# A change to a kernel

A Trainium2 kernel in raw Bass. Each change is traced through the code before it is run; then its result is given, and at the end why.

## The inputs

From the reference program:

~~~python
D_MODEL = 1024
BATCH = 1
SEQ = 512
DEPTH = 1
HEAD_DIM = 64
N_ATTN_HEADS = 8
N_KV_GROUPS = 2
HEADS_PER_GROUP = N_ATTN_HEADS // N_KV_GROUPS
ATTN_WIDTH = N_ATTN_HEADS * HEAD_DIM
CONV_WIDTH = D_MODEL - ATTN_WIDTH
KV_WIDTH = N_KV_GROUPS * HEAD_DIM
N_BRANCH = 3
CMP_BLOCK = 32
CMP_STRIDE = 16
CMP_HIDDEN = 4 * HEAD_DIM
SEL_BLOCK = 64
SEL_TOPK = 16
WINDOW = 512
Q_BLOCK = 128
CONV_K = 3
D_FF = 4 * D_MODEL
IN_WIDTH = ATTN_WIDTH + 6 * KV_WIDTH + N_BRANCH * N_ATTN_HEADS + 3 * CONV_WIDTH
EPS = 1e-6
NEG = -1e30
FORCE_BONUS = 1e4
CHUNK = 64
N_MOD = 6
M_HEADS = 4
M_QK_DIM = 128
M_V_DIM = 256
M_QK_WIDTH = M_HEADS * M_QK_DIM
M_V_WIDTH = M_HEADS * M_V_DIM
CONV_WIDTH_2 = 4
A_HEADS = 8
Q_LORA = 384
KV_LORA = 256
QK_NOPE = 128
QK_ROPE = 64
V_HEAD = 128
A_V_WIDTH = A_HEADS * V_HEAD
ROPE_THETA = 10000.0
N_BRANCHES = 2
IN_SIZES = (M_QK_WIDTH, M_QK_WIDTH, M_V_WIDTH, M_V_WIDTH, M_HEADS, M_HEADS,
            Q_LORA, KV_LORA, QK_ROPE, N_BRANCHES * D_MODEL)
def setup_inputs(seed=0):
    out = dict(first_inputs(seed))
    for name, value in second_inputs(seed + 1).items():
        if name != "x":
            out[name + "_2"] = value
    return out
def setup_inputs(seed=0):
    import zlib
    import numpy as np
    out = dict(_drawn_inputs(seed))
    spreads = {}
    factors = {'g_q': 7.37,
     'g_k': 8.0,
     'b_cmp1': 8.0,
     'b_cmp2': 7.417,
     'g_out': 3.832,
     'g_ffn_norm': 3.667,
     'mod_b_2': 4.92,
     'norm1_g_2': 8.0,
     'conv_w_2': 2.841,
     'conv_b_2': 200.0,
     'igate_b_2': 200.0,
     'fgate_b_2': 7.639,
     'q_norm_g_2': 8.0,
     'kv_norm_g_2': 8.0,
     'w_uq_2': 4.741,
     'norm2_g_2': 7.352,
     'b_group_2': 7.872,
     'b_router_2': 26.764,
     'final_norm_g_2': 21.048}
    for name, (base, spread) in spreads.items():
        noise = np.random.default_rng([zlib.crc32(name.encode()), seed]).standard_normal(out[name].shape)
        drawn = base * np.exp(spread * noise) if base else spread * noise
        out[name] = __import__('jax').numpy.asarray(drawn.astype(out[name].dtype))
    for name, factor in factors.items():
        out[name] = (out[name] * factor).astype(out[name].dtype)
    return out
~~~

## The kernel

This version passes the check below. Parts that the changes do not touch are left out, as marked.

~~~python
from contextlib import ExitStack
import concourse.bass as bass
import numpy as np
from concourse import mybir
F32 = mybir.dt.float32
F32R = mybir.dt.float32r
I32 = mybir.dt.int32
ALU = mybir.AluOpType
ACT = mybir.ActivationFunctionType
AX = mybir.AxisListType
P = 128
T = 512
D = 1024
NT = T // P
KT = D // P
PC = 256
PIECE = KT * PC
# ... lines 18 to 35 left out
NE = 32
NEG_ = 4
EG = NE // NEG_
BS = 64
OVER = 16
NBLK = NE + OVER
AHEAD = 4
WE = 3 * PIECE
NSLOT = 6
WS = 4
# ... lines 46 to 63 left out
    at, out = 0, {}
# ... lines 65 to 69 left out
PAR = columns([("g_mix", 8), ("g_ffn", 8), ("g_out", 8), ("g_q", 1), ("g_k", 3), ("b_cmp1", 4), ("pe", 32),
               ("conv_w", 12), ("w_cmp2", 256), ("b_cmp2", 128), ("c", 8), ("mod_b", 48)])
PAR2 = columns([("g_1", 8), ("g_2", 8), ("conv_w2", 32), ("conv_b2", 8), ("g_cq", 3), ("g_ckv", 2), ("b_if", 8), ("b_gr", 36)])
TAB3 = columns([("dec", 32), ("iota", NBLK), ("thr", 8), ("tok", 2 * NT), ("iota_r", BS), ("iota_b", NBLK + 2), ("final_g", D)])
TAB3_N = TAB3["final_g"][0]
SMW = columns([("gl", KT * 24)])
SMW2 = columns([("if", KT * 8), ("gr", KT * 36)])
TAB2 = columns([("cos", NT * 32), ("sin", NT * 32), ("causal", T), ("chunk", T)])
CON = columns([("ident", P), ("tri", P), ("one", 1), ("mhalf", 1)])
# ... lines 79 to 81 left out
def plan_groups():
# ... lines 83 to 110 left out
                g += [("mod", m, "v")]
                m += 1
# ... lines 113 to 119 stand in the diff
    g += [("crow", h, "v") for h in range(MH)]
    g += [("vm", t, "a") for t in range(8)]
# ... lines 122 to 134 left out
    g += [("yaT", i, "v") for i in range(8)]
    for j in range(4):
# ... lines 137 to 146 stand in the diff
GRING = 3
def last_groups():
# ... lines 149 to 178 left out
def build(nc, x, wp, par_d, con_d, smw_d, bias_d, par2_d, smw2_d, tab2_d, tab3_d, wexp, out):
    with ExitStack() as ctx:
        def sb(name, n, dt=F32):
            return ctx.enter_context(nc.sbuf_tensor(name, [P, n], dt))
        sems = {}
        def S(name):
            if name not in sems:
                sems[name] = ctx.enter_context(nc.semaphore(name))
            return sems[name]
        X = sb("X", NT * D)
        raw = sb("raw", 2 * PIECE)
        par = sb("par", PAR["_"][1])
        con = sb("con", CON["_"][1])
        smh, sml = sb("smh", SMW2["_"][1], F32R), sb("sml", SMW2["_"][1], F32R)
        st = sb("st", 384)
# ... lines 194 to 199 stand in the diff
                return dense.enter_context(nc.sbuf_tensor(name, [P, n], dt))
            wh, wl = part("wh", 2 * PIECE), part("wl", 2 * PIECE)
# ... lines 202 to 204 left out
        dn_h, gu_h, dn_l = sb("dn_h", PIECE), sb("gu_h", 2 * PIECE), sb("dn_l", PIECE)
        gu_y, dn_y = sb("gu_y", 2 * PIECE), [sb(f"dn_y{i}", PIECE) for i in range(2)]
        smw = arena[:, 0:SMW["_"][1]]
        smw2 = arena[:, 0:SMW2["_"][1]]
        x_spill = nc.dram_tensor("x_spill", (P, NT * D), F32).ap()
        Xv = X[:, :].rearrange("p (t n) -> p t n", t=NT)
        def AR(a, n):
            return arena[:, a:a + n]
        def cols(t, table, name):
            a, b = table[name]
            return t[:, a:b]
        ident = cols(con, CON, "ident")
        one = cols(con, CON, "one")
# ... lines 218 to 222 left out
        Oat = Zq
# ... lines 224 to 230 stand in the diff
        pTc = csv.rearrange("p (r n) -> p r n", r=2)
# ... lines 232 to 259 left out
        Hhv, Hlv = (t[:, :].rearrange("p (k n) -> p k n", k=KT) for t in (Hh, Hl))
# ... lines 261 to 266 left out
        def small(n):
            nst[0] += n
            assert nst[0] <= 384
            return st[:, nst[0] - n:nst[0]]
# ... lines 271 to 288 left out
        modv = modc.rearrange("p (m k) -> p m k", m=6)
        nst[0] = 64
        ss2, ms2, rstd2 = small(NT), small(NT), small(NT)
        aff1, aff2 = small(KT), small(KT)
# ... lines 293 to 297 left out
        cc_ = small(16).rearrange("p (t n) -> p t n", t=NT)
        nm, emn, den, rr = small(16), small(16), small(16), small(16)
# ... lines 300 to 305 stand in the diff
        To = AR(4096, 4096).rearrange("p (t n) -> p t n", t=NT)
# ... lines 307 to 334 left out
        g1row = AR(4096, 1024)
# ... lines 336 to 342 stand in the diff
        g2row = AR(13312, 512)
        yb = AR(13824, D).rearrange("p (u n) -> p u n", u=2)
        tab3 = AR(14848, TAB3_N)
        at = [14848 + TAB3_N]
        final_g = gu_w[0][:, 0:D]
        def AT(n):
            at[0] += n
            assert at[0] <= 18560
            return AR(at[0] - n, n)
        def v3(n):
            return AT(NT * n).rearrange("p (t n) -> p t n", t=NT)
        Lg, gsh, gex, okey = v3(36), v3(4), v3(4), v3(4)
        oh_g, insh, key8, oh1, oh2, d2 = v3(4), v3(8), v3(8), v3(8), v3(8), v3(8)
# ... lines 356 to 362 stand in the diff
        ps64 = AT(32)
        own64 = AT(32)
        cmpe = AT(OVER)
        bexpf = AT(OVER)
        dst_r, dst_b = AT(8), AT(8)
        dst_ri = AT(8).bitcast(I32)
        place = AR(12288, 8 * BS).rearrange("p (c n) -> p c n", c=8)
        block_tok = AR(12288 + 8 * BS, 8 * (NBLK + 2)).rearrange("p (c n) -> p c n", c=8)
# ... lines 371 to 377 stand in the diff
        idxc, idxp = AT(WS).bitcast(I32), AT(WS).bitcast(I32)
        nblkf = AT(1)
        nblk_i = AT(1).bitcast(I32)
        actf = AT(2 * P).rearrange("p (u n) -> p u n", u=2)
        tanhg, acth = (raw[BS:P, n:n + 512].rearrange("p (u n) -> p u n", u=2) for n in (0, 512))
        xg = raw[:, :].rearrange("p (u n) -> p u n", u=WS)
# ... lines 384 to 386 left out
        SA = [ctx.enter_context(nc.psum_tensor(f"SA{i}", [P, 512], F32)) for i in range(2)]
        PB = [ctx.enter_context(nc.psum_tensor(f"PB{i}", [P, 512], F32)) for i in range(2)]
        OB = ctx.enter_context(nc.psum_tensor("OB", [P, 512], F32))
        SPL = {p: n for n, p in enumerate(split_pieces())}
        ORDER = all_pieces()
        def wait_group(eng, what, i):
            eng.wait_ge(S("group_filled"), GIDX[what, i] + 1)
            return G[GIDX[what, i] % GRING]
        def free_group(ins, what, i):
            ins.then_inc(S("bank_freed_" + GROUPS[GIDX[what, i]][2]), 1)
        def wait_freed(eng, what, i):
            e, n = freed_count(GIDX[what, i])
            eng.wait_ge(S("bank_freed_" + e), n)
# ... lines 400 to 436 left out
        def _(sp):
            def expert_gu(b):
                sp.dma_start(wgu[b % NSLOT], wexp[b, :, 0:2 * PIECE]).then_inc(S(f"gu_loaded{b % NSLOT}"), 16)
            def expert_dn(b):
                sp.dma_start(wdn[b % NSLOT], wexp[b, :, 2 * PIECE:WE]).then_inc(S(f"down_loaded{b % NSLOT}"), 16)
# ... lines 442 to 446 left out
            for n, p in enumerate(ORDER):
# ... lines 448 to 459 left out
                slot, loaded, _ = raw_slot(p)
                sp.dma_start(slot, wp[n]).then_inc(loaded, 16)
# ... lines 462 to 469 stand in the diff
                if p == ("vm", 0):
# ... lines 471 to 481 left out
                if p == ("wout", 0):
                    sp.wait_ge(S("values_summed"), A0 + len(aunits))
                    sp.dma_start(X[:, :], x_spill).then_inc(S("x_back"), 16)
                if n == 1:
                    sp.wait_ge(S("sml_done"), 1)
                    sp.dma_start(AR(0, BIAS["_"][1]), bias_d).then_inc(S("bias_loaded"), 16)
            wait_freed(sp, "ba", 7)
            sp.dma_start(tab3, tab3_d[:, 0:TAB3_N]).then_inc(S("tab3_loaded"), 16)
            expert_gu(1)
            expert_dn(1)
            expert_dn(2)
# ... lines 493 to 509 stand in the diff
                sp.wait_ge(S("y_ready"), b + 1)
                expert_dn(b + NSLOT)
            sp.wait_ge(S("bexp_ready"), 1)
            blocks = sp.value_load(nblk_i[0:1, :], min_val=0, max_val=OVER)
            with sp.Fori(0, OVER // WS) as i:
                for v in range(WS):
                    with sp.If(WS * i + v < blocks):
                        e = sp.value_load(bexp_i[0:1, bass.ds(WS * i + v, 1)], min_val=0, max_val=NE - 1)
                        s, _ = over_slot(v)
                        sp.wait_ge(S("up_ready"), NE - WS + WS * i + v + 1)
                        sp.dma_start(wgu[s].rearrange("p (o n) -> p o n", o=1),
                                     wexp[bass.ds(e, 1), :, 0:2 * PIECE].rearrange("o p n -> p o n")).then_inc(S(f"gu_loaded{s}"), 16)
                        sp.wait_ge(S("y_ready"), NE - WS + WS * i + v + 1)
# ... lines 523 to 534 left out
        def _(pool):
            c = [0]
            def own(ins):
                c[0] += 1
                ins.then_inc(S("pool_step"), 1)
                pool.wait_ge(S("pool_step"), c[0])
# ... lines 541 to 548 left out
            sp_list = split_pieces()
# ... lines 550 to 554 left out
            pool.tensor_tensor(sml[:, 0:SMW["_"][1]], smw, smh[:, 0:SMW["_"][1]].bitcast(F32), ALU.subtract).then_inc(S("sml_done"), 1)
# ... lines 556 to 579 left out
            pool.wait_ge(S("ss_x"), 2)
            pool.wait_ge(S("ss_last"), 2)
            rstd_of(rstd, ms, ss, NT, D).then_inc(S("rstd_x"), 1)
# ... lines 583 to 585 left out
            pool.wait_ge(S("ss_x"), 3)
# ... lines 587 to 593 stand in the diff
            low(sp_list[NC3])
# ... lines 595 to 598 left out
            for p in sp_list[NC3 + 1:]:
                low(p)
# ... lines 601 to 609 stand in the diff
                pool.indirect_dma_start(xg[0:BS, v, :], None, xn_rows, bass.IndirectOffsetOnAxis(ap=index, axis=0),
                                        bounds_check=T - 1, oob_is_err=False).then_inc(S(f"xg_loaded{v}"), 16)
            def scatter(u, index):
                pool.indirect_dma_start(y_rows, bass.IndirectOffsetOnAxis(ap=index, axis=0), yb[:, u, :], None,
                                        bounds_check=4 * T - 1, oob_is_err=False).then_inc(S(f"y_stored{u}"), 16)
# ... lines 615 to 623 left out
            pool.wait_ge(S("bexp_ready"), 1)
# ... lines 625 to 648 left out
        def _(act):
            c = [0]
            def own(ins):
                c[0] += 1
                ins.then_inc(S("act_step"), 1)
                act.wait_ge(S("act_step"), c[0])
            sp_list = split_pieces()
            def high(s):
                if s >= len(sp_list):
                    return
                if s >= 2:
                    wait_used(act, sp_list[s - 2])
                act.activation(wh[:, split_slot(s)], wait_raw(act, sp_list[s]), ACT.Copy).then_inc(S("high_split"), 1)
            def squares(n, junk, sums, updates):
                for t in range(NT - 1):
                    if n == 0:
                        act.wait_ge(S(f"x_loaded{t}"), 16)
                    elif t % 2 == 0:
                        wait_freed(act, *updates[t // 2])
                    ins = act.activation(junk[:, t, :], Xv[:, t, :], ACT.Square, accum_out=sums[:, t:t + 1])
                ins.then_inc(S("ss_x"), 1)
            def norm_rows(n, dst, factor):
                act.wait_ge(S("rstd_x"), n + 1)
                for t in (1, 2):
                    act.activation(dst[:, t, :], Xv[:, t, :], ACT.Copy, scale=factor[:, t:t + 1]).then_inc(S("rows_normed"), 1)
# ... lines 674 to 736 left out
            def unit(u):
# ... lines 738 to 740 left out
                act.activation(SP[:, u % 2, 0:nk], SP[:, u % 2, 0:nk], ACT.Exp, scale=-1.0, bias=nmax[:, u % 2:u % 2 + 1],
                               accum_out=rsum[:, ((u // 8) % 2) * 8 + h:((u // 8) % 2) * 8 + h + 1]).then_inc(S("probs_ready"), 1)
# ... lines 743 to 781 left out
            for r in range(FQ):
                for j in range(4):
                    high(s)
                    s += 1
                    for f in range(2):
# ... lines 787 to 794 left out
                        act.activation(Yhv[:, 2 * j + f, :], frelu[:, i % 2, :], ACT.Square).then_inc(S("ffn_high"), 1)
# ... lines 796 to 798 left out
            NB1 = len(first_pieces()) + len(ffn_pieces())
# ... lines 800 to 807 stand in the diff
                act.activation(Hhv[:, f, :], b[:, :], ACT.Identity, scale=aff1[:, f:f + 1], bias=modv[:, 0, f:f + 1]).then_inc(S("h2_high"), 1)
            for i in range(8):
# ... lines 810 to 818 left out
                if i >= 1:
                    act.wait_ge(S("conv2_done"), i)
                    act.activation(cth[:, (i - 1) % 2, :], cacc[:, (i - 1) % 2, :], ACT.Tanh, scale=0.5).then_inc(S("conv2_tanh"), 1)
# ... lines 822 to 899 left out
            def aunit(u):
# ... lines 901 to 903 left out
                act.activation(SP3[:, u % 2, 0:nk], SP3[:, u % 2, 0:nk], ACT.Exp, scale=-1.0, bias=nmax2[:, u % 2:u % 2 + 1],
                               accum_out=rsum2[:, (q % 2) * 8 + h:(q % 2) * 8 + h + 1]).then_inc(S("probs_ready"), 1)
            for t in range(len(aunits) + 4):
                if t < len(aunits):
                    aunit(t)
                if t >= 11 and (t - 11) % 8 == 0:
                    q = (t - 11) // 8
                    for i in range(2):
                        b = wait_group(act, "yaT", 2 * q + i)
                        act.activation(Yhv[:, 4 * i:4 * i + 4, q * P:(q + 1) * P], b[:, :].rearrange("p (f n) -> p f n", f=4), ACT.Copy).then_inc(S("yaT_high"), 1)
# ... lines 914 to 924 left out
            for f in range(KT):
                act.wait_ge(S("merged_done"), f + 1)
                act.activation(Hhv[:, f, :], merged[:, f, :], ACT.Copy).then_inc(S("merged_high"), 1)
# ... lines 928 to 945 stand in the diff
            act.activation(e2, m2, ACT.Exp).then_inc(S("second_exp"), 1)
            def turned_copy(b):
# ... lines 948 to 950 left out
                act.activation(actf[:, b % 2, :], AB[b % 2][:, 0:2 * BS], ACT.Copy).then_inc(S("act_copied"), 1)
            for b in range(NE):
# ... lines 953 to 957 left out
                act.activation(tanhg[:, b % 2, :], GU[b % 2][0:BS, 0:256], ACT.Tanh, scale=0.5).then_inc(S("tanh_ready"), 1)
# ... lines 959 to 975 left out
        def _(dve):
            c = [0]
            def own(ins):
                c[0] += 1
                ins.then_inc(S("dve_step"), 1)
                dve.wait_ge(S("dve_step"), c[0])
            def square_last(dst, sums, *update):
                if update:
                    wait_freed(dve, *update)
                else:
                    for t in (0, NT - 1):
                        dve.wait_ge(S(f"x_loaded{t}"), 16)
                dve.tensor_tensor_reduce(dst[:, NT - 1, :], Xv[:, NT - 1, :], Xv[:, NT - 1, :], 1.0, 0.0, ALU.mult, ALU.add,
                                         sums[:, NT - 1:NT]).then_inc(S("ss_last"), 1)
            def norm_rows(n, dst, factor):
                dve.wait_ge(S("rstd_x"), n + 1)
                for t in (0, 3):
                    dve.tensor_scalar(dst[:, t, :], Xv[:, t, :], factor[:, t:t + 1], None, ALU.mult).then_inc(S("rows_normed"), 1)
# ... lines 994 to 1287 left out
                        m += 1
# ... lines 1289 to 1295 stand in the diff
            dve.wait_ge(S("aff_ready"), 1)
            norm_rows(2, hraw2, rstd2)
# ... lines 1298 to 1306 left out
            b = wait_group(dve, "ifT", 0)
            free_group(dve.tensor_tensor(ifr, b[:, 0:32].rearrange("p (t n) -> p t n", t=NT),
                                         cols(par, PAR2, "b_if").unsqueeze(1).to_broadcast([P, NT, 8]), ALU.add), "ifT", 0)
            wait_freed(dve, "ifT", 0)
# ... lines 1311 to 1316 stand in the diff
                dve.wait_ge(S("conv2_tanh"), i + 1)
# ... lines 1318 to 1421 left out
            for t in range(NT):
                b = wait_group(dve, "qr", t)
                bx = b[:, :].rearrange("p (h n) -> p h n", h=8)
                dst = qrr[:, t, :].rearrange("p (h n) -> p h n", h=8)
# ... lines 1426 to 1472 left out
            def merged_low(f):
                dve.wait_ge(S("merged_high"), f + 1)
                dve.tensor_tensor(Hlv[:, f, :], merged[:, f, :], Hhv[:, f, :].bitcast(F32), ALU.subtract).then_inc(S("merged_low"), 1)
            for i in range(8):
# ... lines 1477 to 1483 left out
                wait_freed(dve, "ba", i)
# ... lines 1485 to 1525 stand in the diff
            first_of(oh_g, okey, gsh, 4)
            own(dve.tensor_tensor(ing4.rearrange("p (t e g) -> p t e g", t=NT, e=EG), Lg[:, :, 4:36].rearrange("p t (g e) -> p t e g", g=NEG_),
# ... lines 1528 to 1533 left out
            dve.tensor_reduce(m2.unsqueeze(2), d2, AX.X, ALU.max).then_inc(S("second_ready"), 1)
            dve.wait_ge(S("second_ready"), 1)
            own(dve.tensor_tensor(d2, d2, bc(m2, EG), ALU.subtract))
# ... lines 1537 to 1576 stand in the diff
            own(dve.tensor_tensor(Sl, Sl, Tmp, ALU.add))
            own(dve.tensor_tensor(Sl, Sl, ps64.unsqueeze(1).to_broadcast([P, NT, 32]), ALU.add))
# ... lines 1579 to 1587 left out
            own(dve.tensor_tensor(block_tok, block_tok, second.unsqueeze(2).to_broadcast([P, 8, NBLK + 2]), ALU.mult))
# ... lines 1589 to 1601 stand in the diff
                dve.wait_ge(S("xt_ready"), b + 1)
                dve.tensor_tensor(xgT[:, u, :, :], XT[u][:, :].rearrange("p (k n) -> p k n", k=KT), a2b, ALU.mult).then_inc(S("xt_scaled"), 1)
                dve.wait_ge(S("xt_scaled"), b + 1)
                dve.tensor_tensor(xgT[:, u, :, :], xgT[:, u, :, :], s2b, ALU.add).then_inc(S("xgT_ready"), 1)
            def gated(b, u):
                dve.wait_ge(S("tanh_ready"), b + 1)
                dve.scalar_tensor_tensor(acth[:, u, :], tanhg[:, u, :], 1.0, GU[u][0:BS, 0:256], ALU.add, ALU.mult).then_inc(S("tanh_free"), 1)
                dve.wait_ge(S("tanh_free"), b + 1)
                dve.tensor_tensor(acth[:, u, :], acth[:, u, :], GU[u][BS:2 * BS, 0:256], ALU.mult).then_inc(S("act_whole"), 1)
# ... lines 1611 to 1649 left out
        def _(pe):
            done = [0]
            def group(what, i):
                n = GIDX[what, i]
                assert n == done[0], (what, i, n, done[0])
                done[0] += 1
                if n >= GRING:
                    e, k = freed_count(n - GRING)
                    pe.wait_ge(S("bank_freed_" + e), k)
                return G[n % GRING]
            def filled(ins):
                ins.then_inc(S("group_filled"), 1)
# ... lines 1662 to 1670 left out
            def rows(what, p, act=None, kts=range(KT), names=None, ready=None):
                h, l = act or (Hhv, Hlv)
                a, b = (w.rearrange("p (k n) -> p k n", n=PC) for w in weights(p))
                for tp in range(2):
                    bank = group(what, names[tp] if names else tp)
                    for j in range(2):
                        t = 2 * tp + j
                        for k in kts:
                            if ready is not None and tp == j == 0:
                                pe.wait_ge(S("ffn_sq"), ready + k + 1)
                            ins = split3(bank[:, j * PC:(j + 1) * PC], (h[:, k, t * P:(t + 1) * P], l[:, k, t * P:(t + 1) * P]),
                                         (a[:, k, :], b[:, k, :]), k == kts[0], k == kts[-1])
                    filled(ins)
            def transposes(what, i, srcs, width=P, parts=P):
                bank = group(what, i)
                for j, s in enumerate(srcs):
                    ins = pe.transpose(bank[:, j * width:(j + 1) * width] if parts == P else bank[:, j * parts:(j + 1) * parts], s, ident[0:parts, 0:parts])
                filled(ins)
# ... lines 1689 to 1693 left out
            def narrow(what, lo, n, source):
                bank = group(what, 0)
                a, b = (w[:, lo:lo + KT * n].rearrange("p (k n) -> p k n", k=KT) for w in (smh, sml))
                for k in range(KT):
                    wait_freed(pe, source, k)
                    ins = split3(bank[0:n, :], (a[:, k, :], b[:, k, :]), (Hhv[:, k, :], Hlv[:, k, :]), k == 0, k == KT - 1)
                filled(ins)
            def narrow_turned(what, src, n):
                wait_freed(pe, what, 0)
                bank = group(what + "T", 0)
                for t in range(NT):
                    ins = pe.transpose(bank[:, t * n:(t + 1) * n], src[:, t * P:(t + 1) * P], ident[0:n, 0:n])
                filled(ins)
# ... lines 1707 to 1799 left out
            def turned(u):
                ty, q, h = units[u]
                pe.wait_ge(S("probs_ready"), u + 1)
                if u >= 2:
                    pe.wait_ge(S("pt_copied"), u - 1)
                for k in range(q + 1):
                    ins = pe.transpose(PB[u % 2][:, k * P:(k + 1) * P], SP[:, u % 2, k * P:(k + 1) * P], ident)
                ins.then_inc(S("probs_transposed"), 1)
# ... lines 1808 to 1897 left out
            pe.wait_ge(S("sml_done"), 2)
# ... lines 1899 to 1909 left out
            for j in range(4):
# ... lines 1911 to 1916 stand in the diff
            tri = cols(con, CON, "tri")
# ... lines 1918 to 1955 left out
            def c3_third(t):
# ... lines 1957 to 1963 left out
                for jj, k in steps[(0, 6, 11)[part]:(6, 11, 16)[part]]:
                    tt = 2 * tp + jj
# ... lines 1966 to 2000 left out
            for i in range(8):
                t, half = divmod(i, 2)
# ... lines 2003 to 2053 left out
            for i in range(2):
                bank = group("g1r", i)
# ... lines 2056 to 2083 stand in the diff
            pe.matmul(bank[:, 0:32], nbc[0:32, :].to_broadcast([32, P]), triex[0:32, :], start=True, stop=True)
# ... lines 2085 to 2100 stand in the diff
                    for j in range(2):
                        ins = pe.matmul(GU[u][BS * j:BS * j + BS, 0:256], xgT[:, u, k, :], wg[:, j, k, :], start=k == 0, stop=k == KT - 1)
# ... lines 2103 to 2115 left out
            def act_turned(u, first):
                for f in range(2):
                    args = AB[u][:, f * BS:(f + 1) * BS], acth[:, u, f * P:(f + 1) * P], ident[BS:P, BS:P]
# ... lines 2119 to 2124 stand in the diff
                act_turned(b % 2, pe.transpose)
                if b + 3 < NE + 2:
                    rows_of(b + 3)
                pe.wait_ge(S(f"down_loaded{b % NSLOT}"), slot_count(b))
# ... lines 2129 to 2132 left out
            def rows_of(b):
                pe.wait_ge(S(f"xg_loaded{b % AHEAD}"), xg_count(b))
# ... lines 2135 to 2186 left out
    second = {"qk": 0, "vm": 1024, "om": 2048, "gm": 3784, "ga": 4808}
# ... lines 2188 to 2220 left out
    par = [_col(inp[n][0]) for n in ("g_mix_norm", "g_ffn_norm", "g_out")]
# ... lines 2222 to 2233 left out
    con = [np.eye(P), np.triu(np.ones((P, P))), np.ones((P, 1)), np.full((P, 1), -0.5)]
# ... lines 2235 to 2237 left out
    tok = np.arange(T).reshape(NT, P).T
# ... lines 2239 to 2246 left out
    bias = [a.reshape(P, -1) for a in (alibi, cmpb, seen)]
# ... lines 2248 to 2252 left out
    par, par2 = _parameters(inputs)
    con, bias, tab2 = _constants()
    dense, w_in_2 = _kxn(inputs["w_in"][0][:, 1280:1304]), inputs["w_in_2"][0]
    route = np.concatenate([inputs["w_group_2"][0], inputs["w_router_2"][0]], 1)
    tab3 = np.concatenate([_rows(np.arange(32, 0, -1)), _rows(np.arange(NBLK)), _rows(BS * np.arange(8) + 1),
                           np.arange(T).reshape(NT, P).T, np.arange(T).reshape(NT, P).T, _rows(np.arange(BS)),
                           _rows(BS * np.arange(NBLK + 2)), _rows(inputs["final_norm_g_2"])], 1, dtype=np.float32)
# ... lines 2260 to 2278 left out
~~~

## The check

Each version is built for the chip and then run in the instruction-level simulator with its race detector on. The run must end, and the outputs must be finite and agree with the reference within bounds. A version can fail by a data race, a semaphore race, a deadlock, NaN or inf, wrong values, a read of memory that it has not written, or a refusal by the build. The simulator fills memory that was never written with NaN and refuses most reads of bytes that still belong to an earlier tile. The race detector takes semaphore waits and drains, with what follows from them, as order. Queue order serves between TensorE's matmuls and transposes, except in the row-tile case below; on another engine it does not order a compute instruction's write after an earlier compute instruction's read, whatever the distance. It also counts as data races, when nothing orders them, two engines on one PSUM bank and 32-partition quadrant, reads included; two matmuls from different row tiles of one tiling mode into one bank and quadrant; and two Pool instructions in which different Q7 cores both read or both write the same 16 partitions, the cores being counted from each operand's start partition. A wait on an engine's compute instruction covers its earlier compute instructions. Most reads of SBUF or PSUM bytes last written under another tensor's name are refused, padding included.

## Change 1, to the kernel above

~~~diff
--- before.py
+++ after.py
@@ -113,7 +113,7 @@
     g += [("h2", f, "v") for f in range(KT)]
     g += [("if", 0, "v")]
     g += [("qk", f, "a") for f in range(2)]
-    g += [("ifT", 0, "v")]
+    g += [("ifT", 0, "v"), ("lb", 0, "v")]
     g += [("qk", f, "a") for f in range(2, 8)]
     g += [("om", t, "a") for t in range(8)]
     g += [("cum", 0, "v")]
@@ -137,10 +137,11 @@
         g += [("ga", 2 * j + f, "a") for f in range(2)]
         g += [("ba", 2 * j + f, "v") for f in range(2)]
     g += [("g1r", i, "a") for i in range(2)]
+    g += [("g2r", i, "a") for i in range(2)]
     g += [("wout", i, "v") for i in range(8)]
-    g += [("g2r", i, "a") for i in range(2)]
-    g += [("h3", f, "v") for f in range(KT)]
-    g += [("gr", 0, "v"), ("grT", 0, "v"), ("cnt", 0, "v"), ("rank", 0, "v"), ("pstart", 0, "v"), ("bexp", 0, "v"), ("slots", 0, "v")]
+    g += [("xT", n, "v" if n in (5, 7) else "a") for n in range(2 * NT)]
+    g += [("gr", 0, "v"), ("grT", 0, "v")]
+    g += [("cnt", 0, "v"), ("rank", 0, "v"), ("pstart", 0, "v"), ("slots", 0, "v")]
     return g
 GROUPS = plan_groups()
 GIDX = {(w, i): n for n, (w, i, _) in enumerate(GROUPS)}
@@ -194,6 +195,9 @@
         with ExitStack() as early:
             early.enter_context(nc.sbuf_tensor("below_keys", [P, 12416], F32))
             keys = early.enter_context(nc.sbuf_tensor("keys", [P, 4096], F32R))
+        with ExitStack() as late:
+            late.enter_context(nc.sbuf_tensor("below_route", [P, 13824], F32))
+            route = late.enter_context(nc.sbuf_tensor("route", [P, 258], F32R))
         arena = sb("arena", 18560)
         with ExitStack() as dense:
             def part(name, n, dt=F32R):
@@ -224,7 +228,6 @@
         Zk = AR(7296, 2048).rearrange("p (t n) -> p t n", t=NT)
         gl_rows = AR(10368, 512)[0:24, :]
         if_rows = AR(17536, 512)[0:8, :]
-        gr_rows = AR(12288, 512)[0:36, :]
         Zv = AR(9344, 1024).rearrange("p (t s n) -> p t s n", t=NT, s=2)
         cpre = AR(16512, 512)[0:62, :]
         csv, cpv = gu_y[:, 2048:3072], gu_y[:, 3072:4096]
@@ -300,6 +303,10 @@
         ssc, msc, rsc = small(8), small(8), small(8)
         xpad_done = small(1)
         ssc_done = small(1)
+        lbias = small(36)
+        wgr = par[:, 160:160 + KT * 36].rearrange("p (k n) -> p k n", k=KT)
+        xT = gu_h[:, :].rearrange("p (k n) -> p k n", k=KT)
+        gr_rows = AR(12288, 256)
         rsum2, nmax2, rinv = small(16), small(2), small(16)
         hraw2 = AR(8192, 4096).rearrange("p (t n) -> p t n", t=NT)
         qkT = AR(0, 4096).rearrange("p (f n) -> p f n", f=8)
@@ -336,7 +343,8 @@
         wtmp = AR(5120, 1024).rearrange("p (r n) -> p r n", r=2)
         xn_rows = nc.dram_tensor("xn_rows", (T, D), F32).ap()
         y_rows = nc.dram_tensor("y_rows", (2 * T * 2, D // 2), F32).ap()
-        hraw3 = AR(0, 4096).rearrange("p (t n) -> p t n", t=NT)
+        xn = raw[:, :].rearrange("p (t n) -> p t n", t=NT)
+        tri_r, one_r, Aa = route[:, 0:P], route[:, P:P + 2], route[:, P + 2:2 * P + 2].rearrange("p (t n) -> p t n", t=NT)
         wgu = [AR(3 * PIECE, 2 * PIECE), gu_y[:, :], gu_w[0][:, :], gu_w[1][:, :], AR(PIECE, 2 * PIECE), gu_h[:, :]]
         wdn = [AR(5 * PIECE, PIECE), dn_y[0][:, :], dn_y[1][:, :], AR(0, PIECE), dn_h[:, :], dn_l[:, :]]
         xgT = AR(12288, 1024).rearrange("p (u k n) -> p u k n", u=2, k=KT)
@@ -356,7 +364,7 @@
         gmx, gsum, pg, km, m1, m2, e2, w1c, w2c = (AT(NT) for _ in range(9))
         slots = AT(8)
         ing4 = AT(NT * 32)
-        A1, A2, Aa, Sl, Tmp = v3(32), v3(32), v3(32), v3(32), v3(32)
+        A1, A2, Sl, Tmp = v3(32), v3(32), v3(32), v3(32)
         cntc, nbc, pend = AT(1), AT(1), AT(1)
         nb8 = AT(8)
         triex = AT(32)
@@ -371,7 +379,7 @@
         bexp_i = AT(OVER).bitcast(I32)
         slot_i = AT(NBLK + AHEAD).bitcast(I32)
         pair_i = AT(NBLK + AHEAD).bitcast(I32)
-        pair_f, none_f, slot_f = (AT(NBLK + AHEAD) for _ in range(3))
+        slot_f = AT(NBLK + AHEAD)
         second = AT(8)
         half_of = AT(1)
         dst_i = AT(8).bitcast(I32)
@@ -462,8 +470,8 @@
                 if p == ("qk", 0):
                     wait_freed(sp, "mod", MOD_PIECES - 1)
                     wait_group(sp, "down", 0)
-                    sp.dma_start(par[:, 0:PAR2["_"][1]], par2_d).then_inc(S("par2_loaded"), 16)
-                    sp.dma_start(smw2, smw2_d).then_inc(S("smw2_loaded"), 16)
+                    sp.dma_start(par[:, 0:PAR2["_"][1]], par2_d).then_inc(S("second_tables_loaded"), 16)
+                    sp.dma_start(smw2, smw2_d).then_inc(S("second_tables_loaded"), 16)
                 if p == ("om", 0):
                     sp.wait_ge(S("rows_normed"), 3 * NT)
                     sp.dma_start(x_spill, X[:, :]).then_inc(S("x_spilled"), 16)
@@ -493,17 +501,14 @@
             wait_group(sp, "wout", 7)
             expert_gu(2)
             expert_gu(3)
-            sp.wait_ge(S("rows_normed"), 4 * NT)
-            sp.dma_start(xn_rows.rearrange("(t p) n -> p t n", p=P), hraw3).then_inc(S("xn_stored"), 16)
-            sp.wait_ge(S("xn_stored"), 16)
-            wait_group(sp, "h3", KT - 1)
             wait_freed(sp, "wout", 7)
             expert_gu(4)
-            expert_dn(3)
+            sp.wait_ge(S("rows_normed"), 4 * NT)
+            sp.dma_start(xn_rows.rearrange("(t p) n -> p t n", p=P), xn).then_inc(S("xn_stored"), 16)
+            for b in range(3, NSLOT):
+                expert_dn(b)
             wait_group(sp, "gr", 0)
-            expert_dn(4)
             expert_gu(5)
-            expert_dn(5)
             for b in range(NE - NSLOT):
                 sp.wait_ge(S("up_ready"), b + 1)
                 expert_gu(b + NSLOT)
@@ -587,7 +592,7 @@
             pool.wait_ge(S("ss_last"), 3)
             rstd_of(rstd2, ms2, ss2, NT, D).then_inc(S("rstd_x"), 1)
             pool.wait_ge(S("smh_done"), 2)
-            pool.tensor_tensor(sml[:, :], smw2, smh[:, :].bitcast(F32), ALU.subtract).then_inc(S("sml_done"), 1)
+            pool.tensor_tensor(sml[:, 0:SMW2["gr"][0]], smw2[:, 0:SMW2["gr"][0]], smh[:, 0:SMW2["gr"][0]].bitcast(F32), ALU.subtract).then_inc(S("sml_done"), 1)
             NC3 = NB1 + 15
             for p in sp_list[NB1:NC3]:
                 low(p)
@@ -601,9 +606,6 @@
             pool.wait_ge(S("ss_x"), 4)
             pool.wait_ge(S("ss_last"), 4)
             rstd_of(rstd2, ms2, ss2, NT, D).then_inc(S("rstd_x"), 1)
-            pool.wait_ge(S("high_split"), len(sp_list))
-            pool.memset(xg[0:BS, :, :], 0.0).then_inc(S("xg_zeroed"), 1)
-            pool.wait_ge(S("xg_zeroed"), 1)
             pool.wait_ge(S("slot_idx_ready"), 1)
             pool.wait_ge(S("xn_stored"), 16)
             def gather(v, index):
@@ -800,8 +802,8 @@
             assert s == NB1 + 1
             squares(2, hraw2, ss2, [("down", 30), ("down", 31)])
             norm_rows(2, hraw2, rstd2)
-            act.wait_ge(S("smw2_loaded"), 16)
-            act.activation(smh[:, :], smw2, ACT.Copy).then_inc(S("smh_done"), 1)
+            act.wait_ge(S("second_tables_loaded"), 32)
+            act.activation(smh[:, 0:SMW2["gr"][0]], smw2[:, 0:SMW2["gr"][0]], ACT.Copy).then_inc(S("smh_done"), 1)
             act.wait_ge(S("aff_ready"), 1)
             for f in range(KT):
                 b = wait_group(act, "h2", f)
@@ -928,18 +930,27 @@
             for i in range(2):
                 b = wait_group(act, "g1r", i)
                 free_group(act.activation(g1row[:, i * 512:(i + 1) * 512], b[:, :], ACT.Copy, scale=0.5), "g1r", i)
-            while s < len(sp_list):
-                high(s)
-                s += 1
-            squares(3, hraw3, ss2, [("wout", 6), ("wout", 7)])
             for i in range(2):
                 b = wait_group(act, "g2r", i)
                 r = slice(BS * i, BS * i + BS)
                 free_group(act.activation(g2row[r, :], b[r, :], ACT.Copy, scale=0.5), "g2r", i)
-            norm_rows(3, hraw3, rstd2)
-            for f in range(KT):
-                b = wait_group(act, "h3", f)
-                act.activation(Hhv[:, f, :], b[:, :], ACT.Identity, scale=aff2[:, f:f + 1], bias=modv[:, 3, f:f + 1]).then_inc(S("h3_high"), 1)
+            while s < len(sp_list):
+                high(s)
+                s += 1
+            def turned(n):
+                t, half = divmod(n, 2)
+                b = wait_group(act, "xT", n)
+                free_group(act.activation(xT[:, 4 * half:4 * half + 4, t * P:(t + 1) * P], b[:, :].rearrange("p (f n) -> p f n", f=4), ACT.Copy), "xT", n)
+            wait_freed(act, "wout", 6)
+            for t in range(2):
+                act.activation(xn[:, t, :], Xv[:, t, :], ACT.Square, accum_out=ss2[:, t:t + 1])
+            for n in range(5):
+                turned(n)
+            act.activation(xn[:, 2, :], Xv[:, 2, :], ACT.Square, accum_out=ss2[:, 2:3]).then_inc(S("ss_x"), 1)
+            turned(6)
+            act.wait_ge(S("rstd_x"), 4)
+            for t in range(NT):
+                act.activation(xn[:, t, :], Xv[:, t, :], ACT.Copy, scale=rstd2[:, t:t + 1]).then_inc(S("rows_normed"), 1)
             act.wait_ge(S("group_shifted"), 1)
             act.activation(gex, gsh, ACT.Exp).then_inc(S("group_exp"), 1)
             act.wait_ge(S("second_ready"), 1)
@@ -1289,7 +1300,7 @@
             square_last(hraw2, ss2, "down", 31)
             dve.wait_ge(S("ffn_high"), 32)
             own(dve.memset(xpad, 0.0))
-            dve.wait_ge(S("par2_loaded"), 16)
+            dve.wait_ge(S("second_tables_loaded"), 32)
             wait_freed(dve, "mod", MOD_PIECES - 1)
             own(dve.scalar_tensor_tensor(aff1, modv[:, 1, :], 1.0, cols(par, PAR2, "g_1"), ALU.add, ALU.mult))
             dve.scalar_tensor_tensor(aff2, modv[:, 4, :], 1.0, cols(par, PAR2, "g_2"), ALU.add, ALU.mult).then_inc(S("aff_ready"), 1)
@@ -1311,6 +1322,9 @@
             dve.scalar_tensor_tensor(fabs, ifr[:, :, 4:8], -1.0, ifr[:, :, 4:8], ALU.mult, ALU.max).then_inc(S("fabs_ready"), 1)
             own(dve.tensor_scalar(lf, ifr[:, :, 4:8], 0.0, None, ALU.min))
             dve.memset(xpad_done, 0.0).then_inc(S("xpad_zeroed"), 1)
+            dve.tensor_tensor(wgr, smw2[:, SMW2["gr"][0]:SMW2["gr"][1]].rearrange("p (k n) -> p k n", k=KT), aff2.unsqueeze(2).to_broadcast([P, KT, 36]), ALU.mult)
+            b = wait_group(dve, "lb", 0)
+            free_group(dve.tensor_tensor(lbias, b[:, 0:36], cols(par, PAR2, "b_gr"), ALU.add), "lb", 0)
             w4 = cols(par, PAR2, "conv_w2").rearrange("p (f k) -> p f k", k=4)
             b4 = cols(par, PAR2, "conv_b2")
             def silu_of(i):
@@ -1485,41 +1499,51 @@
                 dve.tensor_tensor(merged[:, i, :], merged[:, i, :], tba[:, i % 2, :], ALU.add).then_inc(S("merged_done"), 1)
             for f in (6, 7):
                 merged_low(f)
+            def routing_tables():
+                dve.wait_ge(S("tab3_loaded"), 16)
+                dve.tensor_copy(tri_r, cols(con, CON, "tri"))
+                dve.tensor_copy(one_r, one.to_broadcast([P, 2]))
+                dve.tensor_scalar(second[:, 0:4], cols(tab3, TAB3, "tok")[:, 0:4], -8.0 * T, None, ALU.add)
+                dve.tensor_scalar(second[:, 4:8], cols(tab3, TAB3, "tok")[:, 4:8], -7.0 * T, None, ALU.add)
+                dve.memset(half_of[0:BS, :], 16.0 * T)
+                dve.memset(half_of[BS:P, :], 16.0 * T + 1)
+                dve.memset(slot_i.bitcast(F32), float(T))
+                dve.tensor_tensor(triex[0:32, :], cols(con, CON, "tri")[0:32, 0:32], ident[0:32, 0:32], ALU.subtract)
             wait_freed(dve, "g1r", 1)
             dve.wait_ge(S("x_back"), 16)
             for j in range(4):
                 for tp in range(2):
                     i = 2 * j + tp
+                    if i == 2:
+                        routing_tables()
                     b = wait_group(dve, "wout", i)
                     w = wtmp[:, i % 2, :].rearrange("p (t n) -> p t n", t=2)
                     own(dve.tensor_tensor(w, b[:, :].rearrange("p (t n) -> p t n", t=2),
                                           g1row[:, j * PC:(j + 1) * PC].unsqueeze(1).to_broadcast([P, 2, PC]), ALU.mult))
                     xs = Xv[:, 2 * tp:2 * tp + 2, j * PC:(j + 1) * PC]
                     free_group(dve.tensor_tensor(xs, xs, w, ALU.add), "wout", i)
-            square_last(hraw3, ss2, "wout", 7)
-            norm_rows(3, hraw3, rstd2)
-            dve.wait_ge(S("tab3_loaded"), 16)
-            ftmp3 = xgT.rearrange("p u k n -> p u (k n)")
-            for f in range(KT):
-                b = wait_group(dve, "h3", f)
-                dve.wait_ge(S("h3_high"), f + 1)
-                own(dve.tensor_scalar(ftmp3[:, f % 2, :], b[:, :], aff2[:, f:f + 1], modv[:, 3, f:f + 1], ALU.mult, ALU.add))
-                free_group(dve.tensor_tensor(Hlv[:, f, :], ftmp3[:, f % 2, :], Hhv[:, f, :].bitcast(F32), ALU.subtract), "h3", f)
+            square_last(xn, ss2, "wout", 7)
+            for n in (5, 7):
+                b = wait_group(dve, "xT", n)
+                free_group(dve.tensor_copy(xT[:, 4:8, (n // 2) * P:(n // 2 + 1) * P], b[:, :].rearrange("p (f n) -> p f n", f=4)), "xT", n)
             def bc(a, n):
                 return a.unsqueeze(2).to_broadcast([P, NT, n])
             dec = cols(tab3, TAB3, "dec")
             def first_of(dst, key, x, n):
-                own(dve.tensor_scalar(key, x, 0.0, None, ALU.is_ge))
-                own(dve.tensor_tensor(key, key, dec[:, 32 - n:32].unsqueeze(1).to_broadcast([P, NT, n]), ALU.mult))
+                own(dve.scalar_tensor_tensor(key, x, 0.0, dec[:, 32 - n:32].unsqueeze(1).to_broadcast([P, NT, n]), ALU.is_ge, ALU.mult))
                 own(dve.tensor_reduce(km.unsqueeze(2), key, AX.X, ALU.max))
                 own(dve.tensor_tensor(dst, key, bc(km, n), ALU.is_equal))
-            wait_freed(dve, "h3", KT - 1)
+            dve.wait_ge(S("rstd_x"), 4)
             b = wait_group(dve, "gr", 0)
-            free_group(dve.tensor_copy(gr_rows, b[0:36, :]), "gr", 0)
+            free_group(dve.tensor_copy(gr_rows[0:100, :], b[0:100, 0:256]), "gr", 0)
             b = wait_group(dve, "grT", 0)
-            free_group(dve.tensor_tensor(Lg, b[:, 0:144].rearrange("p (t n) -> p t n", t=NT),
-                                         cols(par, PAR2, "b_gr").unsqueeze(1).to_broadcast([P, NT, 36]), ALU.add), "grT", 0)
+            for h, bank in enumerate((SA[0], b)):
+                tt = slice(2 - 2 * h, 4 - 2 * h)
+                ins = dve.tensor_tensor(Lg[:, tt, :], bank[:, 36 * tt.start:36 * tt.stop].rearrange("p (t n) -> p t n", t=2),
+                                        rstd2[:, tt].unsqueeze(2).to_broadcast([P, 2, 36]), ALU.mult)
+            free_group(ins, "grT", 0)
             wait_freed(dve, "grT", 0)
+            own(dve.tensor_tensor(Lg, Lg, lbias.unsqueeze(1).to_broadcast([P, NT, 36]), ALU.add))
             own(dve.tensor_reduce(gmx.unsqueeze(2), Lg[:, :, 0:4], AX.X, ALU.max))
             dve.tensor_tensor(gsh, Lg[:, :, 0:4], bc(gmx, 4), ALU.subtract).then_inc(S("group_shifted"), 1)
             dve.wait_ge(S("group_shifted"), 1)
@@ -1537,40 +1561,18 @@
             first_of(oh2, key8, d2, EG)
             for A, oh in ((A1, oh1), (A2, oh2)):
                 own(dve.tensor_tensor(A.rearrange("p t (g e) -> p t g e", g=NEG_), bc4(oh_g), oh.unsqueeze(2).to_broadcast([P, NT, NEG_, EG]), ALU.mult))
-            own(dve.tensor_scalar(second[:, 0:4], cols(tab3, TAB3, "tok")[:, 0:4], 1.0, None, ALU.add))
-            own(dve.tensor_scalar(second[:, 4:8], cols(tab3, TAB3, "tok")[:, 4:8], 1.0 + T, None, ALU.add))
-            own(dve.memset(half_of[0:BS, :], -2.0))
-            own(dve.memset(half_of[BS:P, :], -1.0))
-            own(dve.memset(pair_f, 0.0))
-            own(dve.tensor_tensor(triex[0:32, :], cols(con, CON, "tri")[0:32, 0:32], ident[0:32, 0:32], ALU.subtract))
             dve.tensor_tensor(Aa, A1, A2, ALU.add).then_inc(S("assigned"), 1)
-            dve.wait_ge(S("assigned"), 1)
-            dve.wait_ge(S("group_exp"), 1)
-            own(dve.tensor_reduce(gsum.unsqueeze(2), gex, AX.X, ALU.add))
-            own(dve.reciprocal(pg, gsum))
-            dve.wait_ge(S("second_exp"), 1)
-            own(dve.tensor_scalar(gsum, e2, 1.0, None, ALU.add))
-            own(dve.reciprocal(gsum, gsum))
-            own(dve.tensor_tensor(w1c, pg, gsum, ALU.mult))
-            own(dve.tensor_tensor(w2c, w1c, e2, ALU.mult))
             b = wait_group(dve, "cnt", 0)
             free_group(dve.tensor_copy(cntc[0:32, :], b[0:32, 0:1]), "cnt", 0)
             wait_freed(dve, "cnt", 0)
             own(dve.tensor_scalar(nb8[0:32, :], cols(tab3, TAB3, "thr")[0:32, :], cntc[0:32, :], None, ALU.is_le))
             dve.tensor_reduce(nbc[0:32, :], nb8[0:32, 1:8], AX.X, ALU.add).then_inc(S("nb_ready"), 1)
             b = wait_group(dve, "rank", 0)
-            free_group(dve.tensor_tensor(Sl, b[:, 0:128].rearrange("p (t n) -> p t n", t=NT), Aa, ALU.subtract), "rank", 0)
+            free_group(dve.tensor_tensor(Sl, b[:, 0:128].rearrange("p (t n) -> p t n", t=NT), Aa.bitcast(F32), ALU.subtract), "rank", 0)
             b = wait_group(dve, "pstart", 0)
             own(dve.tensor_scalar(ps64, b[:, 0:32], float(BS), float((NE - 1) * BS), ALU.mult, ALU.add))
-            own(dve.tensor_copy(nblkf, b[:, 33:34]))
+            dve.tensor_copy(nblkf, b[:, 33:34])
             free_group(dve.tensor_copy(pend[0:32, :], b[0:32, 32:33]), "pstart", 0)
-            wait_freed(dve, "pstart", 0)
-            dve.tensor_scalar(cmpe[0:32, :], cols(tab3, TAB3, "iota")[0:32, 0:OVER], pend[0:32, :], None, ALU.is_ge).then_inc(S("ended_ready"), 1)
-            b = wait_group(dve, "bexp", 0)
-            free_group(dve.tensor_scalar(bexpf, b[:, 0:OVER], float(NE - 1), None, ALU.min), "bexp", 0)
-            wait_freed(dve, "bexp", 0)
-            own(dve.tensor_copy(nblk_i, nblkf))
-            dve.tensor_copy(bexp_i[:, :], bexpf).then_inc(S("bexp_ready"), 1)
             own(dve.tensor_tensor(own64, cols(tab3, TAB3, "iota_b")[:, 0:NE], ps64, ALU.subtract))
             own(dve.tensor_scalar(Tmp, Sl, float(BS), None, ALU.is_lt))
             own(dve.tensor_tensor(Tmp, Tmp, own64.unsqueeze(1).to_broadcast([P, NT, 32]), ALU.mult))
@@ -1589,13 +1591,23 @@
             dve.tensor_tensor(place, cols(tab3, TAB3, "iota_r").unsqueeze(1).to_broadcast([P, 8, BS]),
                               dst_r.unsqueeze(2).to_broadcast([P, 8, BS]), ALU.is_equal).then_inc(S("places_ready"), 1)
             b = wait_group(dve, "slots", 0)
-            own(dve.tensor_copy(pair_f[:, 0:NBLK + 2], b[:, 0:NBLK + 2]))
-            own(dve.tensor_scalar(none_f, pair_f, 0.0, 16.0 * T, ALU.is_equal, ALU.mult))
-            own(dve.tensor_scalar(slot_f, pair_f, T + 0.5, -float(T), ALU.is_gt, ALU.mult))
-            own(dve.tensor_tensor(slot_f, slot_f, none_f, ALU.add))
-            own(dve.scalar_tensor_tensor(slot_i, pair_f, -1.0, slot_f, ALU.add, ALU.add))
-            own(dve.tensor_scalar(pair_f, pair_f, 2.0, half_of, ALU.mult, ALU.add))
-            dve.tensor_tensor(pair_i, pair_f, none_f, ALU.add).then_inc(S("slot_idx_ready"), 1)
+            own(dve.tensor_scalar(slot_f[:, 0:NBLK + 2], b[:, 0:NBLK + 2], -7.0 * T, -float(T), ALU.is_ge, ALU.mult))
+            dve.scalar_tensor_tensor(slot_i[:, 0:NBLK + 2], b[:, 0:NBLK + 2], 8.0 * T, slot_f[:, 0:NBLK + 2], ALU.add, ALU.add).then_inc(S("slot_idx_ready"), 1)
+            free_group(dve.tensor_scalar(pair_i[:, 0:NBLK + 2], b[:, 0:NBLK + 2], 2.0, half_of, ALU.mult, ALU.add), "slots", 0)
+            wait_freed(dve, "slots", 0)
+            dve.tensor_scalar(cmpe[0:32, :], cols(tab3, TAB3, "iota")[0:32, 0:OVER], pend[0:32, :], None, ALU.is_ge).then_inc(S("ended_ready"), 1)
+            dve.wait_ge(S("group_exp"), 1)
+            own(dve.tensor_reduce(gsum.unsqueeze(2), gex, AX.X, ALU.add))
+            own(dve.reciprocal(pg, gsum))
+            dve.wait_ge(S("second_exp"), 1)
+            own(dve.tensor_scalar(gsum, e2, 1.0, None, ALU.add))
+            own(dve.reciprocal(gsum, gsum))
+            own(dve.tensor_tensor(w1c, pg, gsum, ALU.mult))
+            own(dve.tensor_tensor(w2c, w1c, e2, ALU.mult))
+            own(dve.tensor_copy(nblk_i, nblkf))
+            dve.wait_ge(S("ended_summed"), 1)
+            own(dve.tensor_scalar(bexpf, OB[:, 0:OVER], float(NE - 1), None, ALU.min))
+            dve.tensor_copy(bexp_i[:, :], bexpf).then_inc(S("bexp_ready"), 1)
             a2b = aff2.unsqueeze(2).to_broadcast([P, KT, BS])
             s2b = modv[:, 3, :].unsqueeze(2).to_broadcast([P, KT, BS])
             def scale_shift(b, u):
@@ -1911,6 +1923,11 @@
                 features("qk", ("qk", j), 2 * j)
                 if j == 0:
                     narrow_turned("if", if_rows, 8)
+                    bank = group("lb", 0)
+                    for k in range(KT):
+                        ins = pe.matmul(bank[:, 0:36], modv[:, 3, k:k + 1].to_broadcast([P, P]),
+                                        smw2[:, SMW2["gr"][0] + 36 * k:SMW2["gr"][0] + 36 * k + 36], start=k == 0, stop=k == KT - 1)
+                    filled(ins)
             for j in range(4):
                 rows("om", ("om", j), names=[2 * j, 2 * j + 1])
             pe.wait_ge(S("lf_ready"), 1)
@@ -2056,28 +2073,46 @@
                 for k in range(4):
                     ins = pe.matmul(bank[:, k * P:(k + 1) * P], modv[:, 2, 4 * i + k:4 * i + k + 1].to_broadcast([P, P]), ident, start=True, stop=True)
                 filled(ins)
-            pe.wait_ge(S("merged_low"), KT)
-            for j in range(4):
-                rows("wout", ("wout", j), names=[2 * j, 2 * j + 1])
             for i in range(2):
                 bank = group("g2r", i)
                 for k in range(4):
                     ins = pe.matmul(bank[:, k * P:(k + 1) * P], modv[:, 5, 4 * i + k:4 * i + k + 1].to_broadcast([P, P]), ident, start=True, stop=True)
                 filled(ins)
-            pe.wait_ge(S("rows_normed"), 4 * NT)
-            for f in range(KT):
-                transposes("h3", f, [hraw3[:, t, f * P:(f + 1) * P] for t in range(NT)])
-            narrow("gr", SMW2["gr"][0], 36, "h3")
-            narrow_turned("gr", gr_rows, 36)
+            pe.wait_ge(S("merged_low"), KT)
+            for j in range(4):
+                rows("wout", ("wout", j), names=[2 * j, 2 * j + 1])
+            def token_turned(t):
+                for half in range(2):
+                    transposes("xT", 2 * t + half, [Xv[:, t, (4 * half + f) * P:(4 * half + f + 1) * P] for f in range(4)])
+            wait_freed(pe, "wout", 6)
+            token_turned(0)
+            token_turned(1)
+            wait_freed(pe, "wout", 7)
+            token_turned(2)
+            token_turned(3)
+            for n in (5, 6, 7):
+                wait_freed(pe, "xT", n)
+            bank = group("gr", 0)
+            for k in range(KT):
+                for j in range(2):
+                    ins = pe.matmul(bank[64 * j:64 * j + 36, 0:256], wgr[:, k, :], xT[:, k, 256 * j:256 * j + 256], start=k == 0, stop=k == KT - 1)
+            filled(ins)
+            wait_freed(pe, "gr", 0)
+            bank = group("grT", 0)
+            for t in range(NT):
+                r = slice(64 * (t // 2), 64 * (t // 2) + 36)
+                dst = (bank, SA[0])[t // 2]
+                ins = pe.transpose(dst[:, t * 36:(t + 1) * 36], gr_rows[r, (t % 2) * P:(t % 2 + 1) * P], ident[r, r])
+            filled(ins)
             pe.wait_ge(S("assigned"), 1)
             bank = group("cnt", 0)
             for t in range(NT):
-                ins = pe.matmul(bank[0:32, 0:1], Aa[:, t, :], one, start=t == 0, stop=t == NT - 1)
+                ins = pe.matmul(bank[0:32, 0:2], Aa[:, t, :], one_r, start=t == 0, stop=t == NT - 1)
             filled(ins)
             bank = group("rank", 0)
             for t in range(NT):
                 for k in range(t + 1):
-                    ins = pe.matmul(bank[:, 32 * t:32 * t + 32], tri if k == t else one.to_broadcast([P, P]), Aa[:, k, :], start=k == 0, stop=k == t)
+                    ins = pe.matmul(bank[:, 32 * t:32 * t + 32], tri_r if k == t else one_r[:, 0:1].to_broadcast([P, P]), Aa[:, k, :], start=k == 0, stop=k == t)
             filled(ins)
             pe.wait_ge(S("nb_ready"), 1)
             bank = group("pstart", 0)
@@ -2085,16 +2120,15 @@
             pe.matmul(bank[0:32, 32:33], tri[0:32, 0:32], nbc[0:32, :], start=True, stop=True)
             ins = pe.matmul(bank[:, 33:34], one[0:32, :].to_broadcast([32, P]), nbc[0:32, :], start=True, stop=True)
             filled(ins)
-            pe.wait_ge(S("ended_ready"), 1)
-            bank = group("bexp", 0)
-            filled(pe.matmul(bank[:, 0:OVER], one[0:32, :].to_broadcast([32, P]), cmpe[0:32, :], start=True, stop=True))
             pe.wait_ge(S("places_ready"), 1)
             bank = group("slots", 0)
             for c in range(8):
                 for u in range(2):
                     ins = pe.matmul(bank[BS * u:BS * u + BS, 0:NBLK + 2], place[:, c, :], block_tok[:, c, :], start=c == 0, stop=c == 7)
             filled(ins)
-            pe.wait_ge(S("slot_idx_ready"), 1)
+            pe.wait_ge(S("ended_ready"), 1)
+            pe.matmul(OB[:, 0:OVER], one[0:32, :].to_broadcast([32, P]), cmpe[0:32, :], start=True, stop=True).then_inc(S("ended_summed"), 1)
+            wait_freed(pe, "slots", 0)
             def gate_up(b, u, s):
                 wg = wgu[s].rearrange("p (j k n) -> p j k n", j=2, k=KT)
                 for k in range(KT):
@@ -2119,6 +2153,8 @@
                     ins = first(*args) if f == 0 else pe.transpose(*args)
                 ins.then_inc(S("act_turned"), 1)
             def turn_and_down(b):
+                if b == 1:
+                    pe.wait_ge(S("bexp_ready"), 1)
                 pe.wait_ge(S("act_whole"), b + 1)
                 if b >= 2:
                     pe.wait_ge(S("act_copied"), b - 1)
~~~

### Trace

1. Hunks in order.
 - Group plan: `lb` after `ifT`; `g2r` before `wout`; `h3` becomes eight `xT` (5 and 7 freed by v); `bexp` dropped.
 - New tensor `route` [P,258] F32R, overlaying arena 13824..14082.
 - Views: `wgr` par[160:448], `xT` in gu_h, `gr_rows` AR(12288,256), `lbias`, `xn` in raw. `Aa` leaves AT; `pair_f` and `none_f` go.
 - SP: `second_tables_loaded` joins two semaphores; the xn store and expert loads are reordered.
 - Pool: sml only for `if`; the `xg` zeroing goes.
 - Act: smh only for `if`; g2r early; xT copies, squares, four norm copies.
 - DVE: wgr, lbias, `routing_tables`, new logits, new slot coding, late bexp.
 - PE: lb, token transposes, gr in two column halves, F32R counts, OB for ended blocks, a `bexp_ready` wait.

2. Does the ring keep order? PE issues `narrow_turned("if")` (ifT) and then `group("lb", 0)`, matching the plan. The end runs g1r0, g1r1, g2r0, g2r1, wout0..7, xT0..7, gr, grT, cnt, rank, pstart, slots, and PE's calls agree. Act frees xT 0,1,2,3,4,6 in that order and DVE frees 5,7. xT 7 needs xT 4 freed, gr needs 5, grT needs 6, cnt needs 7. All precede the waits on them. No cycle appears.

3. Can the rstd path lock? Pool waits `ss_x` 4 and `ss_last` 4. Act increments `ss_x` at the t=2 square after `turned(4)`; DVE increments `ss_last` before its xT copies. Act waits `rstd_x` 4 only after `turned(6)`, and DVE only after freeing xT 7. Act then adds four to `rows_normed`: 12+4=16, as SP expects.

4. Is smw2 intact for lb and wgr? It sits in AR(0,352), which `qkT` = AR(0,4096) overlays. PE reaches lb after `sml_done` 2, which follows `smh_done` and `second_tables_loaded` 32, so both DMAs have landed. Two DMAs share a semaphore, but the printed waits are for the full 32, which only both can give. The Trainium skill warns about intermediate counts; none is awaited. Could a qk copy land in qkT before lb? `silu_of` is defined after the lb code on DVE, and conv results come after DVE has waited for group lb and `bank_freed`-type steps; the lines filling qkT are left out. `xpad` cannot sit on smw2, because its memset is not ordered with the smw2 load. Nothing printed overwrites it.

5. Does wgr hit live parameters? PAR2 sums to 8+8+32+8+3+2+8+36=105; wgr starts at 160 and overlays old w_cmp2 (76..332) and b_cmp2 (332..460), both from the first half. It ends at 448, below `mod_b` at 468. The write comes after group ifT, past that stage.

6. xn in raw: are weight pieces still being read? Act squares t=0,1 after `wait_freed(act, "wout", 6)`. Group 6 uses the last piece, so its high and low splits are complete. DVE writes xn[:,3] after wout 7. Act rewrites all four after `rstd_x`, which covers both engines. xT 0 being filled puts wout 7's matmuls behind it, and t=2 is touched after xT 4, which PE issues after wout 7 is freed.

7. The zeroing of xg is removed: does a gather with skipped rows leave NaN? `xg[0:64]` is raw[0:64, 0:4096], entirely written as xn under the same name. Pool waits `xn_stored` 16 before gathering, so the store's read is over. Stale rows are finite, and empty slots are not scattered, as step 8 tests.

8. Slot values: first choice is tok−4096, second tok−3584, empty 0. `slot_f` = −512 where v ≥ −3584. slot_i: first tok, second tok+512−512=tok, empty 3584 > 511. pair_i: first 2tok+8192−8192... Correction: 2v is 2tok−8192, plus 8192 gives 2tok; second 2tok−7168+8192 = 2tok+1024; empty 8192 > 2047; the upper half adds 1. All are right. The extra slot_i columns hold the bits of 512.0, a huge integer, out of bounds. pair_i columns from 50 on are unwritten, but only 48 blocks exist to scatter. `slot_idx_ready` now precedes pair_i: does scatter race? A block's y follows DVE's `act_whole`, issued after pair_i and covering it.

9. Logits: gr accumulates into partitions 0..35 and 64..99 of one bank. The zero region is bank × quadrants, and M=36 takes quadrants 0–1 and 2–3, so the two starts do not clash (Trainium skill, PSUM). DVE copies partitions 0..99; rows 36..63 hold xT 5's finite bytes. Transposes for t=0,1 (rows 0) go to the group bank and t=2,3 (rows 64) to SA[0], so two row tiles never share a bank. DVE reads SA[0] 72:144 for t=2,3 and b 0:72 for t=0,1, with rstd2; then lbias is added after `wait_freed`. Algebra: rstd·(x·aff2·w) + shift·w + b. Agrees.

10. route: DVE writes tri_r and one_r as F32R at wout i=2, and Aa as F32R later; all PE reads use that name, and DVE's bitcast too. `yb` overwrites the bytes later as arena and is read as arena. Earlier content of 13824..14082 is over for PE, act (g1r 1 freed) and DVE. 0/1 operands are exact. g2row now comes earlier at 13312..13824; act has passed `merged_done` 8, and DVE's last merged reads matter only if merged lies there, which lines left out decide.

11. Spaces: AT loses 128+104 columns. `small` gains 36 against 384; the full total cannot be formed.

12. OB: PE writes after `ended_ready`; DVE waits `ended_summed`, then `bexp_ready` releases `turn_and_down(1)`. DVE issues `bexp_ready` before the expert work, so no cycle. Which expert role owns OB is in left-out lines; a wait placed at b==1 fits an odd bank of the down stage. gu_h: `expert_gu(5)` waits group gr, PE's last read of xT. dn 3..5 now follow `rows_normed` 16, after every wout matmul.

13. Forecast: no fault is established. The riskiest new accesses are smw2 held under qkT, closed by DVE's `wait_group(dve, "lb", 0)` ahead of the convolution, and OB, closed by `pe.wait_ge(S("bexp_ready"), 1)`. The remaining risk is in overlays whose lines are left out, mostly as a race. A pass is expected.

Verdict before the run: it passes the check (chance of passing: 72 in 100).

### Result

The version passed the check. It also gave the right result on a Trainium2 chip.

## Why change 1 passed

A near version failed with a data race:

~~~text
PsumBankConflict: PSUM bank conflict (core 0): PE WRITE(G2) and the earlier PE WRITE(G2) both use PSUM bank 2, partitions 0-31, and nothing orders them: the earlier instruction is PE instruction #7530 and engine PE is only synchronized with PE instructions through #7528. PSUM collision: two Tensor Engine matmuls from different row tiles (stationary operands at SBUF partitions 0 and 64, tiling mode 64x128) write the same PSUM bank quadrant (partitions 0-127 and 0-127) without ordering. The PE array runs different row tiles of one tiling mode concurrently; on trn2 this is NRT error 1004 (PSUM_COLLISION) at 4 or more fp32 columns per matmul and silently wrong sums at 1-2 columns.
[cut]
~~~

From that version to this one:

~~~diff
--- before.py
+++ after.py
@@ -1538,5 +1538,9 @@
             free_group(dve.tensor_copy(gr_rows[0:100, :], b[0:100, 0:256]), "gr", 0)
             b = wait_group(dve, "grT", 0)
-            free_group(dve.tensor_tensor(Lg, b[:, 0:NT * 36].rearrange("p (t n) -> p t n", t=NT), rstd2.unsqueeze(2).to_broadcast([P, NT, 36]), ALU.mult), "grT", 0)
+            for h, bank in enumerate((SA[0], b)):
+                tt = slice(2 - 2 * h, 4 - 2 * h)
+                ins = dve.tensor_tensor(Lg[:, tt, :], bank[:, 36 * tt.start:36 * tt.stop].rearrange("p (t n) -> p t n", t=2),
+                                        rstd2[:, tt].unsqueeze(2).to_broadcast([P, 2, 36]), ALU.mult)
+            free_group(ins, "grT", 0)
             wait_freed(dve, "grT", 0)
             own(dve.tensor_tensor(Lg, Lg, lbias.unsqueeze(1).to_broadcast([P, NT, 36]), ALU.add))
@@ -2098,5 +2102,6 @@
             for t in range(NT):
                 r = slice(64 * (t // 2), 64 * (t // 2) + 36)
-                ins = pe.transpose(bank[:, t * 36:(t + 1) * 36], gr_rows[r, (t % 2) * P:(t % 2 + 1) * P], ident[r, r])
+                dst = (bank, SA[0])[t // 2]
+                ins = pe.transpose(dst[:, t * 36:(t + 1) * 36], gr_rows[r, (t % 2) * P:(t % 2 + 1) * P], ident[r, r])
             filled(ins)
             pe.wait_ge(S("assigned"), 1)
~~~

The `grT` transposes are where this could most easily have broken. `gr_rows` holds tokens 0–255 at partitions 0–35 and tokens 256–511 at 64–99, so `r = slice(64 * (t // 2), 64 * (t // 2) + 36)` gives `t` = 0, 1 one row tile and `t` = 2, 3 another. Each transpose writes 128 partitions by 36 columns.

Two row tiles of one tiling mode run concurrently, and queue order does not separate their writes to one bank and quadrant. The TensorE and PSUM skill pages, the stated check and the message agree on this.

The near version put all four transposes in `bank`. The message reports two PE writes to G2 from stationary partitions 0 and 64, mode 64x128, which fits its transposes of `t` = 1 and `t` = 2. On silicon the Trainium skill gives error 1004 at 4 or more columns; no chip run of the near version is shown.

Here `dst = (bank, SA[0])[t // 2]` gives each row tile its own bank. `filled(ins)` sits on the last transpose, and matmuls complete in order, so it covers both banks. DVE reads `SA[0]` for `tt` 2:4 and `b` for 0:2, and frees on the second read. PE then waits `assigned`, which follows both reads.

The `gr` matmuls contract over all 128 partitions and differ only in column tile, so sharing one bank is allowed there.

The trace in hindsight. The forecast was right. Step 9 decided it: it put `t` = 0, 1 in the group bank and 2, 3 in `SA[0]`, "so two row tiles never share a bank", and recounted DVE's columns 72:144 and 0:72 correctly. Step 13 nevertheless named smw2 and OB as riskiest.



Steps 4, 10 and 12 rested partly on left-out lines: who fills `qkT`, where `merged` lies, and which expert role owns OB. The odd-bank reading in step 12 was a guess. Step 9 did not check earlier users of `SA[0]`. The passing run shows no race in these places under the detector.

To carry over. When a change splits a TensorE operand over partitions 0 and 64 so that several transposes or matmuls use different row tiles of one tiling mode, check that each row tile writes its own PSUM bank or quadrant, or that a wait or an explicit drain stands between their writes, since queue order does not separate them. Then check that the reader takes each column range from the matching bank.
